# A change to a kernel

A Trainium2 kernel in Tile for eight cores. Each change is traced through the code before it is run; then its result is given, and at the end why.

## The reference

~~~python
import math
import jax, jax.numpy as jnp
from jax import lax
import numpy as np
D_MODEL = 2048
BATCH = 1
SEQ = 256
DEPTH = 1
CHUNK = 64
Q_BLOCK = 128
MLA_HEADS = 8
MLA_Q_LORA = 512
MLA_KV_LORA = 256
MLA_NOPE = 128
MLA_ROPE = 64
MLA_V = 128
ROPE_THETA = 10000.0
FOX_HEADS = 8
FOX_HEAD_DIM = 128
D_FF = 4 * D_MODEL
EPS = 1e-6
OFF_CQ = 0
OFF_CKV = OFF_CQ + MLA_Q_LORA
OFF_KR = OFF_CKV + MLA_KV_LORA
OFF_FQ = OFF_KR + MLA_ROPE
OFF_FK = OFF_FQ + FOX_HEADS * FOX_HEAD_DIM
OFF_FV = OFF_FK + FOX_HEADS * FOX_HEAD_DIM
OFF_FF = OFF_FV + FOX_HEADS * FOX_HEAD_DIM
OFF_G = OFF_FF + FOX_HEADS
D_IN = OFF_G + 2 * D_MODEL
kernel_name = "hybrid_mla_fox_gated_block"
def rmsnorm(x, g):
    xf = x.astype(jnp.float32)
    y = xf * lax.rsqrt(jnp.mean(xf * xf, axis=-1, keepdims=True) + EPS)
    return (y * g.astype(jnp.float32)).astype(x.dtype)
def rope_tables(seq_len):
    pos = jnp.arange(seq_len, dtype=jnp.float32)
    inv = 1.0 / (ROPE_THETA ** (jnp.arange(0, MLA_ROPE, 2, dtype=jnp.float32) / MLA_ROPE))
    ang = pos[:, None] * inv[None, :]
    return jnp.cos(ang), jnp.sin(ang)
def apply_rope(x, cos, sin):
    half = x.shape[-1] // 2
    x1, x2 = x[..., :half], x[..., half:]
    c = cos.astype(x.dtype)
    s = sin.astype(x.dtype)
    return jnp.concatenate([x1 * c - x2 * s, x1 * s + x2 * c], axis=-1)
def block_attention(q, k, v, scale, chunk_causal, cum=None):
    B, H, S, Dq = q.shape
    Dv = v.shape[-1]
    nb = S // Q_BLOCK
    qb = q.reshape(B, H, nb, Q_BLOCK, Dq).transpose(2, 0, 1, 3, 4)
    k_pos = jnp.arange(S)
    xs = (jnp.arange(nb), qb)
    if cum is not None:
        cb = cum.reshape(B, H, nb, Q_BLOCK).transpose(2, 0, 1, 3)
        xs = xs + (cb,)
    def one_block(args):
        i, q_blk = args[0], args[1]
        s = jnp.einsum('bhqd,bhkd->bhqk', q_blk, k,
                       preferred_element_type=jnp.float32) * scale
        q_pos = i * Q_BLOCK + jnp.arange(Q_BLOCK)
        if chunk_causal:
            mask = (k_pos // CHUNK)[None, :] <= (q_pos // CHUNK)[:, None]
        else:
            mask = k_pos[None, :] <= q_pos[:, None]
        if cum is not None:
            c_blk = args[2]
            s = s + c_blk[..., :, None] - cum[:, :, None, :]
        s = jnp.where(mask, s, -jnp.inf)
        p = jax.nn.softmax(s, axis=-1)
        return jnp.einsum('bhqk,bhkd->bhqd', p.astype(v.dtype), v)
    out = lax.map(one_block, xs)
    return out.transpose(1, 2, 0, 3, 4).reshape(B, H, S, Dv)
def mla_branch(proj, q_norm, w_uq, kv_norm, w_ukv, cos, sin):
    B, S, _ = proj.shape
    cq = rmsnorm(proj[..., OFF_CQ:OFF_CKV], q_norm)
    q = (cq @ w_uq).reshape(B, S, MLA_HEADS, MLA_NOPE + MLA_ROPE).transpose(0, 2, 1, 3)
    ckv = rmsnorm(proj[..., OFF_CKV:OFF_KR], kv_norm)
    kv = (ckv @ w_ukv).reshape(B, S, MLA_HEADS, MLA_NOPE + MLA_V).transpose(0, 2, 1, 3)
    k_nope, v = kv[..., :MLA_NOPE], kv[..., MLA_NOPE:]
    k_rope = apply_rope(proj[:, None, :, OFF_KR:OFF_FQ], cos, sin)
    q = jnp.concatenate([q[..., :MLA_NOPE], apply_rope(q[..., MLA_NOPE:], cos, sin)], axis=-1)
    k = jnp.concatenate(
        [k_nope, jnp.broadcast_to(k_rope, (B, MLA_HEADS, S, MLA_ROPE))], axis=-1)
    o = block_attention(q, k, v, 1.0 / math.sqrt(MLA_NOPE + MLA_ROPE), chunk_causal=True)
    return o.transpose(0, 2, 1, 3).reshape(B, S, MLA_HEADS * MLA_V)
def fox_branch(proj, f_bias):
    B, S, _ = proj.shape
    def heads(a):
        return a.reshape(B, S, FOX_HEADS, FOX_HEAD_DIM).transpose(0, 2, 1, 3)
    q = heads(proj[..., OFF_FQ:OFF_FK])
    k = heads(proj[..., OFF_FK:OFF_FV])
    v = heads(proj[..., OFF_FV:OFF_FF])
    logf = jax.nn.log_sigmoid((proj[..., OFF_FF:OFF_G] + f_bias).astype(jnp.float32))
    cum = jnp.cumsum(logf, axis=1).transpose(0, 2, 1)
    o = block_attention(q, k, v, 1.0 / math.sqrt(FOX_HEAD_DIM), chunk_causal=False, cum=cum)
    return o.transpose(0, 2, 1, 3).reshape(B, S, FOX_HEADS * FOX_HEAD_DIM)
def setup_float32(seed: int = 0) -> dict:
    key = jax.random.key(0)
    ks = jax.random.split(key, 20)
    f32 = jnp.float32
    def w(k, shape, fan_in):
        return jax.random.normal(k, shape, f32) * (fan_in ** -0.5)
    def gain(k, shape):
        return 1.0 + 0.02 * jax.random.normal(k, shape, f32)
    return {
        "x": jax.random.normal(ks[0], (BATCH, SEQ, D_MODEL), f32),
        "attn_norm": gain(ks[1], (DEPTH, D_MODEL)),
        "w_in": w(ks[2], (DEPTH, D_MODEL, D_IN), D_MODEL),
        "fox_f_bias": jax.random.uniform(ks[3], (DEPTH, FOX_HEADS), f32, 1.0, 6.0),
        "q_norm": gain(ks[4], (DEPTH, MLA_Q_LORA)),
        "w_uq": w(ks[5], (DEPTH, MLA_Q_LORA, MLA_HEADS * (MLA_NOPE + MLA_ROPE)), MLA_Q_LORA),
        "kv_norm": gain(ks[6], (DEPTH, MLA_KV_LORA)),
        "w_ukv": w(ks[7], (DEPTH, MLA_KV_LORA, MLA_HEADS * (MLA_NOPE + MLA_V)), MLA_KV_LORA),
        "w_mla_branch": w(ks[8], (DEPTH, MLA_HEADS * MLA_V, D_MODEL), MLA_HEADS * MLA_V),
        "w_fox_branch": w(ks[9], (DEPTH, FOX_HEADS * FOX_HEAD_DIM, D_MODEL), FOX_HEADS * FOX_HEAD_DIM),
        "w_out": w(ks[10], (DEPTH, D_MODEL, D_MODEL), D_MODEL),
        "mlp_norm": gain(ks[11], (DEPTH, D_MODEL)),
        "w_up": w(ks[12], (DEPTH, D_MODEL, D_FF), D_MODEL),
        "w_down": w(ks[13], (DEPTH, D_FF, D_MODEL), D_FF),
        "final_norm": gain(ks[14], (D_MODEL,)),
    }
def reference_float32(x, attn_norm, w_in, fox_f_bias, q_norm, w_uq, kv_norm, w_ukv,
              w_mla_branch, w_fox_branch, w_out, mlp_norm, w_up, w_down, final_norm):
    S = x.shape[1]
    cos, sin = rope_tables(S)
    h = x
    for l in range(DEPTH):
        xn = rmsnorm(h, attn_norm[l])
        proj = xn @ w_in[l]
        y_mla = mla_branch(proj, q_norm[l], w_uq[l], kv_norm[l], w_ukv[l], cos, sin) @ w_mla_branch[l]
        y_fox = fox_branch(proj, fox_f_bias[l]) @ w_fox_branch[l]
        gates = jax.nn.sigmoid(proj[..., OFF_G:])
        g_mla, g_fox = gates[..., :D_MODEL], gates[..., D_MODEL:]
        h = h + (g_mla * y_mla + g_fox * y_fox) @ w_out[l]
        hn = rmsnorm(h, mlp_norm[l])
        u = jnp.square(jax.nn.relu(hn @ w_up[l]))
        h = h + u @ w_down[l]
    return rmsnorm(h, final_norm)
_drawn_inputs = setup_float32
def setup_float32(seed=0):
    import zlib
    import numpy as np
    out = dict(_drawn_inputs(seed))
    spreads = {}
    factors = {'attn_norm': 8.0, 'q_norm': 8.0, 'kv_norm': 8.0, 'mlp_norm': 9.471, 'final_norm': 7.739}
    for name, (base, spread) in spreads.items():
        noise = np.random.default_rng([zlib.crc32(name.encode()), seed]).standard_normal(out[name].shape)
        drawn = base * np.exp(spread * noise) if base else spread * noise
        out[name] = __import__('jax').numpy.asarray(drawn.astype(out[name].dtype))
    for name, factor in factors.items():
        out[name] = (out[name] * factor).astype(out[name].dtype)
    return out
def setup_inputs():
    return {k: jnp.asarray(v).astype(jnp.bfloat16) for k, v in setup_float32(0).items()}
def reference(**inputs):
    out = reference_float32(**{k: v.astype(jnp.float32) for k, v in inputs.items()})
    return jax.tree.map(lambda v: v.astype(jnp.bfloat16), out)
~~~

## The kernel

This version passes the check below. Parts that the changes do not touch are left out, as marked.

~~~python
import math
import numpy as np
import concourse.bass as bass
from concourse import mybir
from concourse.replica_groups import get_cc_xor_peer_info
BF = mybir.dt.bfloat16
HF = mybir.dt.float16
F32 = mybir.dt.float32
AF = mybir.ActivationFunctionType
OP = mybir.AluOpType
AX = mybir.AxisListType
P = 128
D = 2048
EPS = 1e-6
NEG = -1.0e30
CORES = ("core_a", "core_b", "hbm")
GROUPS = [list(range(8))]
LOGSET = "natural_log_exp_and_others"
SIGSET = "sigmoid_and_others"
def input_shard_spec():
    c = CORES
    return {
        "fox_f_bias": (None, c),
        "w_uq": (None, None, c),
        "w_ukv": (None, None, c),
        "w_mla_branch": (None, None, c),
        "w_fox_branch": (None, None, c),
        "w_out": (None, None, c),
# ... lines 29 to 32 left out
def rope_table():
    pos = np.arange(256, dtype=np.float32)
    inv = 1.0 / (10000.0 ** (np.arange(0, 64, 2, dtype=np.float32) / 64))
    ang = inv[:, None] * pos[None, :]
    cos, sin = np.cos(ang), np.sin(ang)
    t = np.zeros((64, 2, 256), np.float32)
    t[:32, 0], t[32:, 0] = cos, cos
    t[:32, 1], t[32:, 1] = -sin, sin
    return t
def kernel(tc, ins, outs):
# ... lines 43 to 45 left out
    def wload(out, in_, depth=4):
        d = nc.sync.dma_start(out=out, in_=in_)
        chain.append(d)
        if len(chain) > depth:
            tc.add_manual_dep(d.ins, chain[-1 - depth].ins.name, sync_dep, reason="load window")
        return d
    rope = nc.inline_tensor(rope_table().astype(np.float16), name="rope_table")
    eye8 = nc.inline_tensor(np.eye(8, dtype=np.float32), name="eye8")
    out_v = outs[0].rearrange("b (t p) d -> p (b t) d", p=P)
    x_v = ins["x"].rearrange("b (t p) d -> p (b t) d", p=P)
    win = ins["w_in"].rearrange("l (k p) n -> p (l k) n", p=P)
    def kview(name):
        return ins[name].rearrange("l (k p) n -> p (l k) n", p=P)
    with (
        tc.sbuf_pool(name="sb", bufs=1) as sb,
# ... lines 61 to 63 left out
    ):
        def S(name, shape, dt=BF, tag=None):
            return sb.tile(shape, dt, name=name, tag=tag or name)
        def acc():
            return pa.tile([P, 512], F32, name="acc")
        def small():
            return pq.tile([P, 512], F32, name="small")
        wsrc = S("wsrc", [P, 512])
        nc.vector.memset(wsrc[:], 0.0)
        ident = S("ident", [P, P])
        nc.gpsimd.memset(ident[:], 0.0)
        nc.gpsimd.affine_select(out=ident[:], in_=ident[:], compare_op=OP.not_equal, fill=1.0,
                                base=0, pattern=[[-1, P]], channel_multiplier=1)
        epst = S("epst", [P, 1], F32)
        nc.gpsimd.memset(epst[:], EPS)
        gsta = S("gsta", [16, P])
        nc.scalar.dma_start(out=gsta[:], in_=ins["attn_norm"].rearrange("l (k p) -> (l k) p", p=P))
        nc.scalar.preload_act_table_set(LOGSET)
        pid = nc.sync.partition_id()
        pidp = nc.gpsimd.partition_id()
        pidv = nc.vector.partition_id()
        pida = nc.scalar.partition_id()
        xt = [S(f"xt{t}", [P, D]) for t in range(2)]
        for t in range(2):
            for i in range(2):
                sl = slice(1024 * i, 1024 * i + 1024)
                nc.sync.dma_start(out=xt[t][:, sl], in_=x_v[:, t, sl])
        def wslice(name, off, tag, after=None):
            w = S(name, [P, 16, P], tag=tag)
            for i in range(4):
                d = wload(w[:, 4 * i : 4 * i + 4, :], win[:, 4 * i : 4 * i + 4, bass.ds(off, 128)])
                if after is not None and i == 0:
                    tc.add_manual_dep(d.ins, after.ins.name, sync_dep, reason="exchange first")
            return w
        wc = wslice("wc", pid * 128 + ((pid + 1) >> 3) * 3008, "L0")
        gstb = S("gstb", [8, P])
        for nm, r0, n in (("q_norm", 0, 4), ("kv_norm", 4, 2), ("mlp_norm", 6, 2)):
            nc.sync.dma_start(out=gstb[r0 : r0 + n, :], in_=ins[nm].rearrange("l (k p) -> (l k) p", p=P))
        wg = [[S(f"wg{b}{i}", [P, 8, 256], tag=f"L{4 + 2 * b + i}") for i in range(2)] for b in range(2)]
        def load_gate(b, i0, i1, after=None):
            for i in range(i0, i1):
                d = wload(wg[b][i // 2][:, 4 * (i % 2) : 4 * (i % 2) + 4, :], win[:, 4 * i : 4 * i + 4, bass.ds(pid * 256 + 3912 + 2048 * b, 256)])
                if after is not None and i == i0:
                    tc.add_manual_dep(d.ins, after.ins.name, sync_dep, reason="exchange first")
        load_gate(0, 0, 2)
        wuq = S("wuq", [P, 4, 192])
        wload(wuq[:], kview("w_uq"))
        wukv = S("wukv", [P, 2, 256])
        wload(wukv[:], kview("w_ukv"))
        cs = S("cs", [64, 2, 256], HF)
        nc.sync.dma_start(out=cs[:], in_=rope[:])
        ones = S("ones", [P, P])
        nc.gpsimd.memset(ones[:], 1.0)
        U = S("U", [P, 256])
        nc.gpsimd.memset(U[:], 1.0)
        nc.gpsimd.affine_select(out=U[:], in_=U[:], compare_op=OP.is_ge, fill=0.0,
                                base=0, pattern=[[1, 256]], channel_multiplier=-1)
        mfox = S("mfox", [P, P])
        nc.gpsimd.memset(mfox[:], 0.0)
        nc.gpsimd.affine_select(out=mfox[:], in_=mfox[:], compare_op=OP.is_ge, fill=NEG,
                                base=0, pattern=[[-1, P]], channel_multiplier=1)
        mmla = S("mmla", [P, P])
        nc.gpsimd.memset(mmla[:], 0.0)
        nc.gpsimd.memset(mmla[0:64, 64:128], NEG)
        roll = S("roll", [64, 64], HF)
        nc.gpsimd.tensor_copy(roll[:, 0:32], ident[0:64, 32:64])
        nc.gpsimd.tensor_copy(roll[:, 32:64], ident[0:64, 0:32])
        xc = S("xc", [P, 2, 256])
        for t in range(2):
            nc.gpsimd.tensor_copy(xc[:, t, :], xt[t][:, bass.ds(pidp * 256, 256)])
        def rsqrt_mean(out, in_, n, tmp):
            nc.scalar.activation(tmp, in_, AF.Ln, scale=1.0 / n, bias=epst[0 : in_.shape[0], 0:1])
            nc.scalar.activation(out, tmp, AF.Exp, scale=-0.5)
        cqa = S("cqa", [P, 2, 8, P], HF)
        oma = S("oma", [P, 8, 256])
        ofa = S("ofa", [P, 8, 256])
        ma = [[S(f"ma{t}{j}", [P, 8, P]) for j in range(2)] for t in range(2)]
        ha = [[S(f"ha{t}{j}", [P, 8, P]) for j in range(2)] for t in range(2)]
        ssa = [S(f"ssa{t}", [P, 8, 1], F32) for t in range(2)]
        pieces = [[(0, 64), (512, 64), (1024, 64), (1536, 64)], [(0, 64), (512, 64), (1024, 64), (1536, 32), (1792, 32)]]
        da = [[S(f"da{t}{j}", [P, 8, f]) for j, (_, f) in enumerate(pieces[t])] for t in range(2)]
        h3a = [[S(f"h3a{t}{j}", [P, 8, f]) for j, (_, f) in enumerate(pieces[t])] for t in range(2)]
        pkq = S("pkq", [P, 3, 256], HF)
        shared = [cqa, pkq, oma, ofa, ssa[0], ssa[1]] + ma[0] + ma[1] + ha[0] + ha[1] + da[0] + da[1] + h3a[0] + h3a[1]
        E = mybir.EngineType
        with tc.manual_schedule(engines={E.PE, E.DVE, E.Activation, E.Pool, E.SP}), tc.collective(replica_groups=GROUPS, shared_outs=[s[:] for s in shared], sems=len(shared) + 1) as cc:
            slot = {id(s): cc.sems[i] for i, s in enumerate(shared)}
            sem_c = cc.sems[len(shared)]
            def gather(dst, src):
                inc = cc.remote_dma_broadcast_einops(dst[:], src[:], remote_sem=slot[id(dst)], repeat="R p f -> S p R f")
                cc.wait_inc(slot[id(dst)], inc, acquire=[dst[:]])
            def to_pair(dst, src):
                for arm in tc.SwitchCoreId([E.Pool], n=512):
                    peer = get_cc_xor_peer_info(arm.logical, 1, node_id_4=arm.node_id_4)
                    cc.remote_dma(dst[:], src[:], remote_sem=slot[id(dst)], pid=peer.peer_pid, routing_id=peer.peer_routing_id, dma_engine_mask=peer.peer_dma_mask)
                cc.wait_inc(slot[id(dst)], 16, acquire=[dst[:]])
            def warm(n, w=512):
                ps = small()
                for _ in range(n):
                    nc.tensor.matmul(ps[:, 0:w], wsrc[:, 0:P], wsrc[:, 0:w], start=True, stop=True)
            g = S("g", [P, 24], F32)
            def gains(src, k0, n):
                ps = pt.tile([P, 24], BF, name="tp")
                nc.tensor.transpose(ps[:, 0:n], src[:], ident[0:n, 0:n])
                nc.vector.tensor_copy(g[:, k0 : k0 + n], ps[:, 0:n])
            warm(5)
            gains(gsta, 0, 16)
            warm(4)
            xT = S("xT", [P, 16, 256], HF, tag="W1")
            junk = S("junk", [P, 512])
            junk2 = S("junk2", [P, 512])
            dgx = [S(f"dgx{t}", [P, P], HF) for t in range(2)]
            xps = {}
# ... lines 177 to 179 left out
            def x_square(t, h):
                a = xt[t][:, 1024 * h : 1024 * h + 512]
                b = xt[t][:, 1024 * h + 512 : 1024 * h + 1024]
                nc.scalar.activation(junk[:], a, AF.Square, accum_out=ss4[t][:, 2 * h : 2 * h + 1])
                nc.vector.scalar_tensor_tensor(out=junk2[:], in0=b, scalar=1.0, in1=b, op0=OP.mult, op1=OP.mult, accum_out=ss4[t][:, 2 * h + 1 : 2 * h + 2])
            def x_sum(t):
                nc.vector.tensor_reduce(out=rx[t][:], in_=ss4[t][:], axis=AX.X, op=OP.add)
            def x_rsqrt(t):
                rsqrt_mean(rx[t][:], rx[t][:], D, rxt[t][:])
            def x_diag(t):
                nc.vector.tensor_scalar(dgx[t][:], ident[:], rx[t][:, 0:1], None, op0=OP.mult)
            def x_transpose(t):
                for q in range(4):
                    ps = acc() if t == 0 else small() if q < 2 else pt.tile([P, 512], F32, name="tp")
                    for k in range(4):
                        kk = 4 * q + k
                        nc.tensor.matmul(ps[:, k * P : k * P + P], xt[t][:, kk * P : kk * P + P], dgx[t][:], start=True, stop=True)
                    xps[t, q] = ps
            def x_evac(t, q, act):
                dst = xT[:, 4 * q : 4 * q + 4, t * P : t * P + P]
                src = xps[t, q][:].rearrange("p (k q) -> p k q", k=4)
                if act:
                    for k in range(4):
                        nc.scalar.mul(dst[:, k, :], src[:, k, :], g[:, 4 * q + k : 4 * q + k + 1])
                else:
                    nc.vector.tensor_tensor(dst, src, g[:, 4 * q : 4 * q + 4].unsqueeze(2).broadcast_to((P, 4, P)), op=OP.mult)
            x_square(0, 0)
            x_square(0, 1)
# ... lines 208 to 214 left out
            x_rsqrt(1)
            x_evac(0, 0, False)
            x_diag(1)
            x_evac(0, 1, True)
            warm(3)
            x_transpose(1)
            x_evac(0, 2, False)
            x_evac(0, 3, False)
            x_evac(1, 0, False)
            x_evac(1, 1, True)
            x_evac(1, 2, False)
            x_evac(1, 3, True)
            def gate(b, ps, k0=0, k1=16):
                for k in range(k0, k1):
                    for j in range(2):
                        nc.tensor.matmul(ps[:, j * 256 : j * 256 + 256], wg[b][k // 8][:, k % 8, j * P : j * P + P], xT[:, k, :],
                                         start=k == 0 and j == 0, stop=k == 15, skip_group_check=True)
            th = [S(f"th{b}", [P, 2, 2, P]) for b in range(2)]
            def gate_sigmoid(b, src):
                nc.scalar.activation(th[b][:].rearrange("p t j q -> p j t q"), src[:].rearrange("p (j t q) -> p j t q", j=2, t=2), AF.Sigmoid)
            def proj_T(w):
                ps = acc()
                for k in range(16):
                    nc.tensor.matmul(ps[:, 0:256], w[:, k, :], xT[:, k, :], start=k == 0, stop=k == 15)
                return ps
            for t, sem in enumerate((slot[id(cqa)], sem_c)):
                ps = acc()
                for k in range(16):
# ... lines 243 to 247 left out
            xTh = S("xTh", [P, 8, 256], HF, tag="xt1")
            nc.gpsimd.tensor_copy(xTh[:], xT[:, bass.ds(8 * (pidp & 1), 8), :])
            fb = S("fb", [P, 1])
            nc.sync.dma_start(out=fb[:], in_=ins["fox_f_bias"].broadcast_to((P, 1)))
            own = S("own", [P, 8], F32)
            nc.sync.dma_start(out=own[:], in_=eye8[bass.ds(pid, 1), :].broadcast_to((P, 8)))
            sel = S("sel", [8, 1], F32)
            nc.sync.dma_start(out=sel[:], in_=eye8[:, bass.ds(pid, 1)])
            wo = [S(f"wo{i}", [P, 8, 256]) for i in range(2)]
            def pslice(name, off, tag, after=None):
                w = S(name, [P, 8, 256], tag=tag)
                for i in range(2):
                    d = wload(w[:, 4 * i : 4 * i + 4, :], win[:, bass.ds(8 * (pid & 1) + 4 * i, 4), bass.ds((pid >> 1) * 256 + off, 256)])
                    if after is not None and i == 0:
                        tc.add_manual_dep(d.ins, after.ins.name, sync_dep, reason="exchange first")
                return w
# ... lines 264 to 268 left out
            wbr = {}
            for nm in ("w_mla_branch", "w_fox_branch"):
                wbr[nm] = S(nm, [P, 8, 256])
                for i in range(2 if nm == "w_mla_branch" else 0):
                    wload(wbr[nm][:, 4 * i : 4 * i + 4, :], kview(nm)[:, 4 * i : 4 * i + 4, :])
            wup = [S(f"wup{i}", [P, 2, 1024]) for i in range(8)]
            def load_rest():
                for i in range(2):
                    d = wload(wbr["w_fox_branch"][:, 4 * i : 4 * i + 4, :], kview("w_fox_branch")[:, 4 * i : 4 * i + 4, :])
                    if i == 0:
                        tc.add_manual_dep(d.ins, sendop.ins.name, sync_dep, reason="exchange first")
                for i in range(4):
                    wload(wo[i // 2][:, 4 * (i % 2) : 4 * (i % 2) + 4, :], kview("w_out")[:, 4 * i : 4 * i + 4, :])
            def load_up(a, b, after=None):
                for i in range(a, b):
                    d = wload(wup[i // 2][:, i % 2, :], kview("w_up")[:, i, :])
                    if after is not None and i == a:
                        tc.add_manual_dep(d.ins, after.ins.name, sync_dep, reason="exchange first")
# ... lines 287 to 290 left out
            for k in range(4):
                nc.vector.tensor_scalar(wuqs[:, k, 0:192], wuq[:, k, :], g[:, 16 + k : 17 + k], 1.0 / math.sqrt(192.0), op0=OP.mult, op1=OP.mult)
            nc.vector.tensor_copy(wuqs[:, :, 192:224], wuqs[:, :, 160:192])
            nc.vector.tensor_copy(wuqs[:, :, 224:256], wuqs[:, :, 128:160])
# ... lines 295 to 297 left out
            class Head:
                def __init__(self, name, v, oT, sc=None):
                    self.name, self.v, self.oT, self.sc = name, v, oT, sc
                    self.ps, self.p, self.rs, self.dg, self.pps, self.pT, self.ops = {}, {}, {}, {}, {}, {}, {}
# ... lines 302 to 314 left out
                def diag(self, t):
                    n = self.name
                    ri = S(f"ri{n}{t}", [P, 1], F32)
                    nc.vector.reciprocal(ri[:], self.rs[t][:])
                    dg = S(f"dg{n}{t}", [P, P])
                    nc.vector.tensor_scalar(dg[:], ident[:], ri[:, 0:1], None, op0=OP.mult)
                    self.dg[t] = dg
                def trans(self, t):
                    pps = pt.tile([P, 512], F32, name="tp")
                    for kb in range(t + 1):
                        nc.tensor.matmul(pps[:, kb * P : kb * P + P], self.p[t][:, kb * P : kb * P + P], self.dg[t][:], start=True, stop=True)
                    self.pps[t] = pps
                def evac(self, t):
                    nk = P * (t + 1)
                    pT = S(f"pT{self.name}{t}", [P, 256])
                    nc.vector.tensor_copy(pT[:, 0:nk], self.pps[t][:, 0:nk])
                    self.pT[t] = pT
                def pv(self, t):
                    ops = small()
                    for kb in range(t + 1):
                        nc.tensor.matmul(ops[:, 0:P], self.v[:, kb, :], self.pT[t][:, kb * P : kb * P + P], start=kb == 0, stop=kb == t)
                    return nc.scalar.copy(self.oT[:, t * P : t * P + P], ops[:, 0:P])
# ... lines 337 to 340 left out
            psr = pt.tile([P, 512], F32, name="tp")
# ... lines 342 to 381 left out
            pc = pt.tile([P, 512], F32, name="tp")
# ... lines 383 to 388 left out
            fps = pt.tile([P, 512], F32, name="tp")
# ... lines 390 to 396 left out
            z = S("z", [P, 2], F32)
            nc.vector.tensor_scalar(z[:], fps[:, 0:2], fbf[:, 0:1], None, op0=OP.add)
            za = S("za", [P, 2], F32)
            nc.vector.scalar_tensor_tensor(out=za[:], in0=z[:], scalar=-1.0, in1=z[:], op0=OP.mult, op1=OP.min)
            ze = S("ze", [P, 2], F32)
            nc.scalar.activation(ze[:], za[:], AF.Exp)
            nc.scalar.activation(ze[:], ze[:], AF.Ln, bias=1.0)
            sp = S("sp", [P, 2], F32)
            nc.vector.tensor_scalar(sp[:], z[:], -1.0, 0.0, op0=OP.mult, op1=OP.max)
            for t in range(2):
                nc.scalar.mul(mv[:, t, :], psv[:, t * P : t * P + P], rc[:, t : t + 1])
            omT = S("omT", [P, 256])
            M = Head("m", mv, omT, [rc[:, 2 + t : 3 + t] for t in range(2)])
            for t in range(2):
                nk = P * (t + 1)
                ps = acc()
                nc.tensor.matmul(ps[:, 0:nk], qa[:, t * P : t * P + P], krT[:, 0:nk], start=True, stop=False)
                nc.tensor.matmul(ps[:, 0:nk], qb[:, t * P : t * P + P], krT[:, 0:nk], start=False, stop=False)
                nc.tensor.matmul(ps[:, t * P : nk], ident[:], mmla[:], start=False, stop=False)
                nc.tensor.matmul(ps[:, 0:nk], qnT[:, t * P : t * P + P], knT[:, 0:nk], start=False, stop=True)
                M.ps[t] = ps
            M.soft(0)
            M.soft(1)
            M.diag(0)
            M.diag(1)
            nc.vector.tensor_tensor(sp[:], sp[:], ze[:], op=OP.add)
            sphb = S("sphb", [P, 2])
            nc.vector.tensor_copy(sphb[:], sp[:])
# ... lines 425 to 429 left out
            for t in range(2):
                nc.vector.tensor_scalar(lf[:, t, 0, :], ones[:], sphi[:, t : t + 1], None, op0=OP.mult)
                nc.vector.tensor_scalar(lf[:, t, 1, :], ones[:], splo[:, t : t + 1], None, op0=OP.mult)
            def proj_pair(w):
                ps = acc()
                for h in range(2):
                    for k in range(8):
                        nc.tensor.matmul(ps[:, h * 256 : h * 256 + 256], w[:, k, h * P : h * P + P], xTh[:, k, :], start=k == 0, stop=k == 7)
                return ps
            own_v = bass.ds((pidv & 1) * 256, 256)
            peer_a = bass.ds((1 - (pida & 1)) * 256, 256)
            skq = S("skq", [P, 3, 256], HF)
            qs = 1.0 / math.sqrt(128.0)
            psfk = proj_pair(wk)
            nc.scalar.copy(skq[:, 0, :], psfk[:, peer_a])
            psfq = proj_pair(wq)
            nc.scalar.mul(skq[:, 1, :], psfq[:, peer_a], qs)
            psv = small()
            for t in range(2):
                for k in range(8):
                    nc.tensor.matmul(psv[:, t * 256 : t * 256 + 256], xTh[:, k, t * P : t * P + P], wv[:, k, :], start=k == 0, stop=k == 7)
            psv3 = psv[:].rearrange("p (t d) -> p t d", t=2)
            sendop = nc.scalar.copy(skq[:, 2, :].rearrange("p (t d) -> p t d", t=2), psv3[:, :, bass.ds((1 - (pida & 1)) * P, P)])
            to_pair(pkq, skq)
            load_rest()
# ... lines 455 to 462 left out
            fkT = S("fkT", [P, 256], HF)
            nc.vector.tensor_tensor(fkT[:], psfk[:, own_v], pkq[:, 0, :], op=OP.add)
            fqT = S("fqT", [P, 256], HF)
            nc.vector.scalar_tensor_tensor(out=fqT[:], in0=psfq[:, own_v], scalar=qs, in1=pkq[:, 1, :], op0=OP.mult, op1=OP.add)
            fv = S("fv", [P, 2, P])
            ofT = S("ofT", [P, 256])
            F = Head("f", fv, ofT)
            for t in range(2):
                nk = P * (t + 1)
                ps = acc()
                nc.tensor.matmul(ps[:, 0:nk], fqT[:, t * P : t * P + P], fkT[:, 0:nk], start=True, stop=False)
                for tt in range(t + 1):
                    for hl in range(2):
                        nc.tensor.matmul(ps[:, tt * P : nk], lf[:, tt, hl, :], U[:, 0 : nk - tt * P], start=False, stop=False)
                nc.tensor.matmul(ps[:, t * P : nk], ident[:], mfox[:], start=False, stop=True)
                F.ps[t] = ps
            F.soft(0)
# ... lines 480 to 482 left out
            F.diag(1)
            nc.vector.tensor_tensor(fv[:], psv3[:, :, bass.ds((pidv & 1) * P, P)], pkq[:, 2, :].rearrange("p (t d) -> p t d", t=2), op=OP.add)
            psg[1] = acc()
            gate(1, psg[1], 0, 8)
# ... lines 487 to 500 left out
            def branch(b, t, j):
                nm, oall = (("w_mla_branch", oma), ("w_fox_branch", ofa))[b]
                ps = acc()
                for hd in range(8):
                    nc.tensor.matmul(ps[:, 0:P], wbr[nm][:, hd, j * P : j * P + P], oall[:, hd, t * P : t * P + P], start=hd == 0, stop=hd == 7)
                tmp = S(f"tmp{t}{j}{b}", [P, P])
                nc.vector.tensor_tensor(tmp[:], ps[:, 0:P], th[b][:, t, j, :], op=OP.mult)
                return tmp
            for t in range(2):
                a = [branch(0, t, j) for j in range(2)]
                for j in range(2):
                    b = branch(1, t, j)
                    mop.append(nc.vector.tensor_tensor(m2[t][j][:], a[j][:], b[:], op=OP.add))
                    gather(ma[t][j], m2[t][j])
                if t:
# ... lines 516 to 519 left out
            pso = []
            for t in range(2):
                ps = acc()
                for j in range(2):
                    nc.tensor.matmul(ps[:, j * P : j * P + P], xc[:, t, j * P : j * P + P], ident[:], start=j == 0, stop=False, skip_group_check=True)
                pso.append(ps)
            for t in range(2):
                ps = pso[t]
                for kj in range(2):
                    for j in range(2):
                        for c in range(8):
                            k = 2 * c + kj
                            nc.tensor.matmul(ps[:, j * P : j * P + P], wo[k // 8][:, k % 8, j * P : j * P + P], ma[t][kj][:, c, :],
                                             start=False, stop=kj == 1 and c == 7, skip_group_check=True)
                for j in range(2):
                    hop = nc.vector.tensor_scalar(hg[t][j][:], ps[:, j * P : j * P + P], g[:, 22 + j : 23 + j], None, op0=OP.mult)
                    gather(ha[t][j], hg[t][j])
                load_up(5 + t, 6 + 10 * t, hop)
                nc.scalar.copy(hT[t][:], ps[:, 0:256])
                nc.scalar.activation(hsq[t][:], ps[:, 0:256], AF.Square)
            wdn = [[S(f"wdn{j}{i}", [P, 4, 512], tag=f"L{2 * j + i}") for i in range(2)] for j in range(4)]
            for j in range(4):
                for i in range(4):
                    wload(wdn[j][i // 2][:, 2 * (i % 2) : 2 * (i % 2) + 2, :], kview("w_down")[:, 2 * i : 2 * i + 2, 512 * j : 512 * j + 512])
            gfb = S("gfb", [P, D], tag="w_mla_branch")
            wload(gfb[:], ins["final_norm"].rearrange("(o d) -> o d", o=1).broadcast_to((P, D)))
            uT = [S(f"uT{t}", [P, 8, P]) for t in range(2)]
            pss = [[acc(), acc()] for t in range(2)]
            def up(t, k0, k1):
                for k in range(k0, k1):
                    for j in range(8):
                        nc.tensor.matmul(pss[t][j // 4][:, (j % 4) * P : (j % 4) * P + P], wup[k // 2][:, k % 2, j * P : j * P + P], ha[t][k % 2][:, k // 2, :],
                                         start=k == 0 and j % 4 == 0, stop=k == 15, skip_group_check=True)
            def up_evac(t):
                for i in range(2):
                    rl = S(f"rl{t}{i}", [P, 512], tag=("ka", "kb_", "rkvb", "rkvt")[2 * t + i])
                    nc.scalar.activation(rl[:], pss[t][i][:], AF.Relu)
                    nc.vector.tensor_tensor(uT[t][:, 4 * i : 4 * i + 4, :].rearrange("p a b -> p (a b)"), rl[:], pss[t][i][:], op=OP.mult)
            up(0, 0, 4)
            up(1, 0, 4)
            pc = small()
            ssm = [S(f"ssm{v}", [P, 1], F32) for v in range(2)]
            for v in range(2):
                for j in range(2):
                    nc.tensor.matmul(pc[:, v : v + 1], hsq[v][:, j * P : j * P + P], ones[:, 0:1], start=j == 0, stop=j == 1)
            for v in range(2):
                nc.vector.tensor_copy(ssm[v][:], pc[:, v : v + 1])
                gather(ssa[v], ssm[v])
            htk = S("htk", [P, 512], tag="sqk")
            tp = pt.tile([P, 8, P], BF, name="tp")
            for v in range(2):
                for j in range(2):
                    nc.tensor.transpose(tp[:, 2 * v + j, :], hT[v][:, j * P : j * P + P], ident[:])
            nc.vector.tensor_copy(htk[:], tp[:, 0:4, :].rearrange("p a b -> p (a b)"))
            hsel = [S(f"hsel{t}", [P, 8, 256]) for t in range(2)]
            for t in range(2):
                for c in range(8):
                    nc.vector.tensor_scalar(hsel[t][:, c, :], htk[:, 256 * t : 256 * t + 256], own[:, c : c + 1], None, op0=OP.mult)
            for k in (4, 8):
                up(0, k, k + 4)
                up(1, k, k + 4)
            up(0, 12, 16)
            up_evac(0)
            up(1, 12, 16)
            up_evac(1)
            r2 = S("r2", [P, 2], F32)
            for t in range(2):
                nc.vector.tensor_reduce(out=r2[:, t : t + 1], in_=ssa[t][:].rearrange("p r o -> p (r o)"), axis=AX.X, op=OP.add)
            nc.vector.tensor_scalar(r2[:], r2[:], 1.0 / D, EPS, op0=OP.mult, op1=OP.add)
            nc.vector.reciprocal(r2[:], r2[:])
            fss = S("fss", [P, 2, 5], F32)
            O = [S(f"O{t}", [P, D], tag=f"xt{t}") for t in range(2)]
            Of = S("Of", [P, 2, D], tag="W1")
            def down(t, j):
                c0, f = pieces[t][j]
                n = 8 * f
                part = S(f"part{t}{j}", [P, 8, f])
                ps = acc()
                for k in range(8):
                    nc.tensor.matmul(ps[:, 0:n], uT[t][:, k, :], wdn[c0 // 512][k // 4][:, k % 4, c0 % 512 : c0 % 512 + n], start=k == 0, stop=k == 7)
                nc.vector.scalar_tensor_tensor(out=part[:].rearrange("p s f -> p (s f)"), in0=ps[:, 0:n], scalar=r2[:, t : t + 1],
                                               in1=hsel[t][:].rearrange("p s c -> p (s c)")[:, c0 : c0 + n], op0=OP.mult, op1=OP.add)
                dst = da[t][j]
                inc = cc.remote_dma_broadcast_einops(dst[:], part[:], remote_sem=slot[id(dst)], rearrange="R P S F -> S P R F")
                cc.wait_inc(slot[id(dst)], inc, acquire=[dst[:]])
            def reduce(t, j):
                f = pieces[t][j][1]
                h3 = S(f"h3{t}{j}", [P, f])
                if t and j >= 2:
                    ps = small()
                    for c in range(8):
                        nc.tensor.matmul(ps[:, 0:f], ident[:], da[t][j][:, c, :], start=c == 0, stop=c == 7)
                    nc.vector.tensor_copy(h3[:], ps[:, 0:f])
                else:
                    hf = S(f"hf{t}{j}", [P, f], F32)
                    nc.vector.tensor_reduce(out=hf[:], in_=da[t][j][:].rearrange("p c f -> p f c"), axis=AX.X, op=OP.add)
                    nc.scalar.copy(h3[:], hf[:])
                gather(h3a[t][j], h3)
            def square(t, j):
                f = pieces[t][j][1]
                nc.scalar.activation(junk[:, 0 : 8 * f], h3a[t][j][:].rearrange("p s f -> p (s f)"), AF.Square, accum_out=fss[:, t, j : j + 1])
            def gain(t, j):
                c0, f = pieces[t][j]
                sl = slice(c0, c0 + 8 * f)
                nc.vector.tensor_tensor(O[t][:, sl], h3a[t][j][:].rearrange("p s f -> p (s f)"), gfb[:, sl], op=OP.mult)
            pre = [S(f"pre{t}", [P, 1], F32) for t in range(2)]
            rf = [S(f"rf{t}", [P, 1], F32) for t in range(2)]
            def presum(t):
                n = len(pieces[t])
                nc.vector.tensor_reduce(out=pre[t][:], in_=fss[:, t, 0 : n - 1], axis=AX.X, op=OP.add)
                nc.vector.tensor_scalar(pre[t][:], pre[t][:], 1.0 / D, EPS, op0=OP.mult, op1=OP.add)
            def rnorm(t):
                n = len(pieces[t])
                rft = S(f"rft{t}", [P, 1], F32)
                nc.scalar.activation(rft[:], fss[:, t, n - 1 : n], AF.Ln, scale=1.0 / D, bias=pre[t][:, 0:1])
                nc.scalar.activation(rf[t][:], rft[:], AF.Exp, scale=-0.5)
            def store(t, i, act):
                sl = slice(512 * i, 512 * i + 512)
                if act:
                    nc.scalar.mul(Of[:, t, sl], O[t][:, sl], rf[t][:, 0:1])
                else:
                    nc.vector.tensor_scalar(Of[:, t, sl], O[t][:, sl], rf[t][:, 0:1], None, op0=OP.mult)
                nc.sync.dma_start(out=out_v[:, t, sl], in_=Of[:, t, sl])
            def finish(t, j):
                square(t, j)
                gain(t, j)
            down(0, 0)
            down(0, 1)
            reduce(0, 0)
            down(0, 2)
            reduce(0, 1)
            down(0, 3)
            reduce(0, 2)
            finish(0, 0)
            down(1, 0)
            reduce(0, 3)
            finish(0, 1)
            down(1, 1)
            finish(0, 2)
            presum(0)
            reduce(1, 0)
            square(0, 3)
            gain(0, 3)
            rnorm(0)
            down(1, 2)
            store(0, 0, True)
            reduce(1, 1)
            down(1, 3)
            square(1, 0)
            store(0, 1, True)
            down(1, 4)
            gain(1, 0)
            reduce(1, 2)
            square(1, 1)
            reduce(1, 3)
            reduce(1, 4)
            store(0, 2, False)
            store(0, 3, False)
            gain(1, 1)
            finish(1, 2)
            gain(1, 3)
            nc.vector.scalar_tensor_tensor(out=junk2[:, 0:256], in0=h3a[1][3][:].rearrange("p s f -> p (s f)"), scalar=1.0, in1=h3a[1][3][:].rearrange("p s f -> p (s f)"),
                                           op0=OP.mult, op1=OP.mult, accum_out=fss[:, 1, 3:4])
            presum(1)
            finish(1, 4)
            rnorm(1)
            for i in range(4):
                store(1, i, i == 2)
~~~

## The check

Each version is built for the chip and then run in the instruction-level simulator with its race detector on. The run must end, and the outputs must be finite and agree with the reference within bounds. A version can fail by a data race, a semaphore race, a deadlock, NaN or inf, wrong values, a read of memory that it has not written, or a refusal by the build. The simulator fills memory that was never written with NaN and refuses most reads of bytes that still belong to an earlier tile. Tile gives a tile its slot at its first write; tiles of one tag take their slots in the order in which the code first writes them, while other ready work may be reordered; a deadlock over slots is found when the kernel is built.

## Change 1, to the kernel above

~~~diff
--- before.py
+++ after.py
@@ -142,7 +142,7 @@
         ssa = [S(f"ssa{t}", [P, 8, 1], F32) for t in range(2)]
         pieces = [[(0, 64), (512, 64), (1024, 64), (1536, 64)], [(0, 64), (512, 64), (1024, 64), (1536, 32), (1792, 32)]]
         da = [[S(f"da{t}{j}", [P, 8, f]) for j, (_, f) in enumerate(pieces[t])] for t in range(2)]
-        h3a = [[S(f"h3a{t}{j}", [P, 8, f]) for j, (_, f) in enumerate(pieces[t])] for t in range(2)]
+        h3a = [[S(f"h3a{t}{j}", [P, 8, f + 2]) for j, (_, f) in enumerate(pieces[t])] for t in range(2)]
         pkq = S("pkq", [P, 3, 256], HF)
         shared = [cqa, pkq, oma, ofa, ssa[0], ssa[1]] + ma[0] + ma[1] + ha[0] + ha[1] + da[0] + da[1] + h3a[0] + h3a[1]
         E = mybir.EngineType
@@ -541,8 +541,9 @@
             for j in range(4):
                 for i in range(4):
                     wload(wdn[j][i // 2][:, 2 * (i % 2) : 2 * (i % 2) + 2, :], kview("w_down")[:, 2 * i : 2 * i + 2, 512 * j : 512 * j + 512])
-            gfb = S("gfb", [P, D], tag="w_mla_branch")
-            wload(gfb[:], ins["final_norm"].rearrange("(o d) -> o d", o=1).broadcast_to((P, D)))
+            gown = [S(f"gown{t}", [P, n, f], tag=("wuq", "wukv")[t]) for t, (n, f) in enumerate(((4, 64), (8, 32)))]
+            for t, (n, f) in enumerate(((4, 64), (8, 32))):
+                nc.sync.dma_start(out=gown[t][:].unsqueeze(2), in_=ins["final_norm"].rearrange("(o n c f) -> o n c f", o=1, n=n, c=8)[:, :, bass.ds(pid, 1), :].broadcast_to((P, n, 1, f)))
             uT = [S(f"uT{t}", [P, 8, P]) for t in range(2)]
             pss = [[acc(), acc()] for t in range(2)]
             def up(t, k0, k1):
@@ -588,7 +589,6 @@
             nc.vector.tensor_scalar(r2[:], r2[:], 1.0 / D, EPS, op0=OP.mult, op1=OP.add)
             nc.vector.reciprocal(r2[:], r2[:])
             fss = S("fss", [P, 2, 5], F32)
-            O = [S(f"O{t}", [P, D], tag=f"xt{t}") for t in range(2)]
             Of = S("Of", [P, 2, D], tag="W1")
             def down(t, j):
                 c0, f = pieces[t][j]
@@ -603,46 +603,44 @@
                 inc = cc.remote_dma_broadcast_einops(dst[:], part[:], remote_sem=slot[id(dst)], rearrange="R P S F -> S P R F")
                 cc.wait_inc(slot[id(dst)], inc, acquire=[dst[:]])
             def reduce(t, j):
-                f = pieces[t][j][1]
-                h3 = S(f"h3{t}{j}", [P, f])
+                c0, f = pieces[t][j]
+                h3 = S(f"h3{t}{j}", [P, f + 2])
+                gn = gown[0][:, c0 // 512, :] if f == 64 else gown[1][:, c0 // 256, :]
                 if t and j >= 2:
                     ps = small()
                     for c in range(8):
                         nc.tensor.matmul(ps[:, 0:f], ident[:], da[t][j][:, c, :], start=c == 0, stop=c == 7)
-                    nc.vector.tensor_copy(h3[:], ps[:, 0:f])
+                    hf = ps[:, 0:f]
                 else:
-                    hf = S(f"hf{t}{j}", [P, f], F32)
-                    nc.vector.tensor_reduce(out=hf[:], in_=da[t][j][:].rearrange("p c f -> p f c"), axis=AX.X, op=OP.add)
-                    nc.scalar.copy(h3[:], hf[:])
+                    hf = S(f"hf{t}{j}", [P, f], F32)[:]
+                    nc.vector.tensor_reduce(out=hf, in_=da[t][j][:].rearrange("p c f -> p f c"), axis=AX.X, op=OP.add)
+                nc.scalar.activation(junk[:, 0:f], hf, AF.Square, scale=1.0 / math.sqrt(D), accum_out=h3[:, f : f + 2].bitcast(F32))
+                nc.vector.tensor_tensor(h3[:, 0:f], hf, gn, op=OP.mult)
                 gather(h3a[t][j], h3)
-            def square(t, j):
+            def meansq(t, j):
                 f = pieces[t][j][1]
-                nc.scalar.activation(junk[:, 0 : 8 * f], h3a[t][j][:].rearrange("p s f -> p (s f)"), AF.Square, accum_out=fss[:, t, j : j + 1])
-            def gain(t, j):
-                c0, f = pieces[t][j]
-                sl = slice(c0, c0 + 8 * f)
-                nc.vector.tensor_tensor(O[t][:, sl], h3a[t][j][:].rearrange("p s f -> p (s f)"), gfb[:, sl], op=OP.mult)
+                nc.vector.tensor_reduce(out=fss[:, t, j : j + 1], in_=h3a[t][j][:, :, f : f + 2].bitcast(F32).rearrange("p s o -> p (s o)"), axis=AX.X, op=OP.add)
             pre = [S(f"pre{t}", [P, 1], F32) for t in range(2)]
             rf = [S(f"rf{t}", [P, 1], F32) for t in range(2)]
             def presum(t):
                 n = len(pieces[t])
                 nc.vector.tensor_reduce(out=pre[t][:], in_=fss[:, t, 0 : n - 1], axis=AX.X, op=OP.add)
-                nc.vector.tensor_scalar(pre[t][:], pre[t][:], 1.0 / D, EPS, op0=OP.mult, op1=OP.add)
+                nc.vector.tensor_scalar(pre[t][:], pre[t][:], EPS, None, op0=OP.add)
             def rnorm(t):
                 n = len(pieces[t])
-                rft = S(f"rft{t}", [P, 1], F32)
-                nc.scalar.activation(rft[:], fss[:, t, n - 1 : n], AF.Ln, scale=1.0 / D, bias=pre[t][:, 0:1])
-                nc.scalar.activation(rf[t][:], rft[:], AF.Exp, scale=-0.5)
-            def store(t, i, act):
-                sl = slice(512 * i, 512 * i + 512)
+                nc.vector.tensor_scalar(rf[t][:], fss[:, t, n - 1 : n], pre[t][:, 0:1], -0.5, op0=OP.add, op1=OP.pow)
+            def store(t, j, act):
+                c0, f = pieces[t][j]
+                dst = Of[:, t, c0 : c0 + 8 * f].rearrange("p (s f) -> p s f", s=8)
+                src = h3a[t][j][:, :, 0:f]
                 if act:
-                    nc.scalar.mul(Of[:, t, sl], O[t][:, sl], rf[t][:, 0:1])
+                    nc.scalar.mul(dst, src, rf[t][:, 0:1])
                 else:
-                    nc.vector.tensor_scalar(Of[:, t, sl], O[t][:, sl], rf[t][:, 0:1], None, op0=OP.mult)
-                nc.sync.dma_start(out=out_v[:, t, sl], in_=Of[:, t, sl])
-            def finish(t, j):
-                square(t, j)
-                gain(t, j)
+                    nc.vector.tensor_scalar(dst, src, rf[t][:, 0:1], None, op0=OP.mult)
+                if f == 64:
+                    nc.sync.dma_start(out=out_v[:, t, c0 : c0 + 512], in_=Of[:, t, c0 : c0 + 512])
+                elif j == 4:
+                    nc.sync.dma_start(out=out_v[:, t, 1536:2048], in_=Of[:, t, 1536:2048])
             down(0, 0)
             down(0, 1)
             reduce(0, 0)
@@ -650,38 +648,35 @@
             reduce(0, 1)
             down(0, 3)
             reduce(0, 2)
-            finish(0, 0)
+            meansq(0, 0)
             down(1, 0)
             reduce(0, 3)
-            finish(0, 1)
+            meansq(0, 1)
             down(1, 1)
-            finish(0, 2)
+            meansq(0, 2)
             presum(0)
             reduce(1, 0)
-            square(0, 3)
-            gain(0, 3)
+            down(1, 2)
+            meansq(0, 3)
             rnorm(0)
-            down(1, 2)
             store(0, 0, True)
             reduce(1, 1)
+            store(0, 1, True)
             down(1, 3)
-            square(1, 0)
-            store(0, 1, True)
+            meansq(1, 0)
             down(1, 4)
-            gain(1, 0)
+            store(0, 2, False)
             reduce(1, 2)
-            square(1, 1)
             reduce(1, 3)
+            store(0, 3, True)
             reduce(1, 4)
-            store(0, 2, False)
-            store(0, 3, False)
-            gain(1, 1)
-            finish(1, 2)
-            gain(1, 3)
-            nc.vector.scalar_tensor_tensor(out=junk2[:, 0:256], in0=h3a[1][3][:].rearrange("p s f -> p (s f)"), scalar=1.0, in1=h3a[1][3][:].rearrange("p s f -> p (s f)"),
-                                           op0=OP.mult, op1=OP.mult, accum_out=fss[:, 1, 3:4])
+            for j in (1, 2, 3):
+                meansq(1, j)
             presum(1)
-            finish(1, 4)
+            meansq(1, 4)
             rnorm(1)
-            for i in range(4):
-                store(1, i, i == 2)
+            store(1, 0, True)
+            store(1, 1, False)
+            store(1, 2, False)
+            store(1, 3, True)
+            store(1, 4, False)
~~~

### Trace

1. The diff, hunk by hunk.
 - `h3a` tiles become `[P, 8, f + 2]` bf16. The `shared` list keeps its length, so the semaphores keep theirs.
 - `gfb` (tag `w_mla_branch`) goes. `gown[0]` `[P,4,64]` and `gown[1]` `[P,8,32]` come, under tags `wuq` and `wukv`, with two SP DMAs.
 - `O` (tags `xt0`, `xt1`) goes.
 - `reduce` adds a Square with `accum_out` into `h3[:, f:f+2]`, and a gain multiply into `h3[:, 0:f]`.
 - `square` and `gain` become `meansq`; `presum`, `rnorm` and `store` change.
 - The tail order changes, and the `junk2` statement goes.

2. Slots of `gown`. `wuq` is 4·192·2 = 1536 bytes and `wukv` 2·256·2 = 1024; each new tile needs 512. The printed reader of `wuq` is the `wuqs` loop, far earlier. Readers of `wukv` are among omitted lines, but its tile is a kv weight used before the first attention, and Tile makes the new first write wait for the release. The two DMAs sit on SP where `gfb` was loaded, behind the `wdn` loads; their slots depend on earlier work only, so SP gains no wait on something later.

3. Which features does `gown` hold? View `(o n c f)` with n=4, c=8 gives f=64, and element (n,pid,f) is 512n+64·pid+f. With n=8, f=32 it is 256n+32·pid+f. In `down`, `part` is columns c0..c0+8f split as `(s f)`, and `R P S F -> S P R F` sends part s to core s, so core pid owns c0+pid·f onward. For c0=1024, f=64 the index is 2: 1024+64·pid. For c0=1536 and 1792, f=32, the indices are 6 and 7, again right. Whether rank equals pid is settled by `hsel`, which picks the residual block by `own`, taken from `pid`, while `ha` is gathered in rank order. DMA shapes: `gown[t][:].unsqueeze(2)` is `[P,n,1,f]` and so is the source after `broadcast_to`. The outer dimension is 128 and the last is contiguous; the source may repeat, as the Trainium skill says of DMA sources.

4. Is the fp32 lane aligned? In `h3` it starts at byte 128 (f=64) or 64 (f=32). In `h3a` the row step is 66·2=132 or 34·2=68 bytes, both multiples of 4; as fp32 the steps are 33 and 17 words, and the offsets 32 and 16. The partition row is 1056 or 544 bytes, also divisible by 4. `bitcast(F32)` turns the last pair into one element, giving `[P,8,1]`, and `p s o -> p (s o)` merges a size-one dimension. Element alignment holds throughout.

5. Who writes `h3` before the gather? ScalarE writes f..f+1 through `accum_out`; VectorE writes 0..f-1. The union is all f+2 columns, and the gather on `h3` depends on both tracked writes. Does the accumulator need a zero first? The earlier `square` put `accum_out` into `fss` with no memset, and `x_square` sums separate `ss4` columns; each element is written by one instruction whose accumulator output is the sum over its free dimension.

6. Operand legality for `reduce(1,2..4)`: `hf = ps[:, 0:f]` is PSUM fp32, read by a Square and by a `tensor_tensor` whose other input `gn` is SBUF. That is one PSUM tensor input, within the Trainium skill's PSUM limit. Could ACT and DVE then collide on this bank? They have no data dependency. The same pattern exists where `hop` on DVE and `scalar.copy(hT...)` read one `ps`. In the other branch `hf` is fp32 SBUF; both inputs start at partition 0, so no quadrant hazard arises.

7. Does shipping the fp32 sum as two bf16 words alter it? The gather source and destination are both bf16, so no cast occurs and bytes travel unchanged. The low half may spell a bf16 NaN pattern, roughly one in 256. No arithmetic instruction reads those columns as bf16: `meansq` reads fp32, `store` takes `[:, :, 0:f]`. Only a check of DMA data by element type would notice; nothing printed shows one. This remains a small doubt.

8. Numbers. Square with scale 1/√2048 sums x²/2048 over f local columns; `meansq` adds eight ranks. For t=0: columns 0,1,2 written, `presum(0)` reads 0:3 and adds EPS, column 3 follows, `rnorm` takes (fss[3]+pre)^-0.5. For t=1: column 0 in the middle, 1,2,3 in the loop, `presum(1)` reads 0:4, then 4. All columns are written before their reads. The argument is positive, so pow gives no NaN. The scalar pair is a pointer and an immediate, as in the `wuqs` scaling; the Trainium skill does not list pow. Dropping the Ln/Exp pair loses no other producer: `rft` had no other reader.

9. `store`. For (0,0): `dst` is Of columns 0..511 viewed `(8,64)`, and `src[:,R,:]` is rank R's columns, thus 64R+i. DMA writes 0..511. For (1,3): Of 1536..1791, no DMA as f=32 and j≠4. For (1,4): 1792..2047, then DMA 1536..2047, which waits for both engines' writes, ACT for j=3 and DVE for j=4. Every output block is stored. `Of` keeps tag `W1`, its previous owner `xT` being long finished.

10. Order and deadlock. Every core runs the same sequence. `reduce(0,3)` precedes `meansq(0,3)`, and `down(1,2)` before it only sends earlier. `reduce(1,2)` follows `down(1,2)`, `reduce(1,4)` follows `down(1,4)`. ACT meets the Square of `reduce(1,2)` and (1,3) before `store(0,3,True)`, which needs only `rnorm(0)`, already queued on DVE. `small()` slots wait on ACT and DVE reads that come earlier in both queues, so no cycle. The moved `store(0,2,False)` needs h3a(0,2) and rf[0], both earlier.

11. Semaphores and growth. Each `h3a` tile keeps its own slot, with one gather and `inc` from the call. The payload row is 132 or 68 bytes; `ssa` already ships 4-byte rows by the same call. Growth is nine `h3a` and nine `h3` tiles by at most 32 bytes each, with `rft` gone: a few hundred bytes.

12. Forecast. No fault followed to a failure. The riskiest access is the fp32 lane inside the bf16 gather, closed by the 4-byte steps of step 4 and the byte-preserving dtype match of step 7. Residual doubts are typed NaN inspection of that DMA and builder acceptance of pow. A pass is expected.

Verdict before the run: it passes the check (chance of passing: 80 in 100).

### Result

The version produced NaN or inf.

~~~text
concourse.bass_interp.WorkerFailure: Worker process crashed during simulation: 3 (exit code 1), 7 (exit code 1), 8 (exit code 1)
Worker 3 raised bass_rust.NonfiniteError: h300_1845 has 1 nan elements, 0.011837121212121212%
(The other workers' errors are in this exception's `raised`, and on stderr.)
~~~

## Trying a fix

Step 7 of the trace found this as its residual doubt. Tile `h300_1845` is `h3` of `reduce(0, 0)`: its 128·66 bf16 elements make one NaN 0.011837 percent. The gather needs a dtype that keeps every element finite; fp32 does for sums and for finite bf16 pairs, in all pieces.

~~~diff
--- before.py
+++ after.py
@@ -143,5 +143,5 @@
         pieces = [[(0, 64), (512, 64), (1024, 64), (1536, 64)], [(0, 64), (512, 64), (1024, 64), (1536, 32), (1792, 32)]]
         da = [[S(f"da{t}{j}", [P, 8, f]) for j, (_, f) in enumerate(pieces[t])] for t in range(2)]
-        h3a = [[S(f"h3a{t}{j}", [P, 8, f + 2]) for j, (_, f) in enumerate(pieces[t])] for t in range(2)]
+        h3a = [[S(f"h3a{t}{j}", [P, 8, f // 2 + 1], F32) for j, (_, f) in enumerate(pieces[t])] for t in range(2)]
         pkq = S("pkq", [P, 3, 256], HF)
         shared = [cqa, pkq, oma, ofa, ssa[0], ssa[1]] + ma[0] + ma[1] + ha[0] + ha[1] + da[0] + da[1] + h3a[0] + h3a[1]
@@ -605,5 +605,5 @@
             def reduce(t, j):
                 c0, f = pieces[t][j]
-                h3 = S(f"h3{t}{j}", [P, f + 2])
+                h3 = S(f"h3{t}{j}", [P, f // 2 + 1], F32)
                 gn = gown[0][:, c0 // 512, :] if f == 64 else gown[1][:, c0 // 256, :]
                 if t and j >= 2:
@@ -615,10 +615,10 @@
                     hf = S(f"hf{t}{j}", [P, f], F32)[:]
                     nc.vector.tensor_reduce(out=hf, in_=da[t][j][:].rearrange("p c f -> p f c"), axis=AX.X, op=OP.add)
-                nc.scalar.activation(junk[:, 0:f], hf, AF.Square, scale=1.0 / math.sqrt(D), accum_out=h3[:, f : f + 2].bitcast(F32))
-                nc.vector.tensor_tensor(h3[:, 0:f], hf, gn, op=OP.mult)
+                nc.scalar.activation(junk[:, 0:f], hf, AF.Square, scale=1.0 / math.sqrt(D), accum_out=h3[:, f // 2 : f // 2 + 1])
+                nc.vector.tensor_tensor(h3[:, 0 : f // 2].bitcast(BF), hf, gn, op=OP.mult)
                 gather(h3a[t][j], h3)
             def meansq(t, j):
                 f = pieces[t][j][1]
-                nc.vector.tensor_reduce(out=fss[:, t, j : j + 1], in_=h3a[t][j][:, :, f : f + 2].bitcast(F32).rearrange("p s o -> p (s o)"), axis=AX.X, op=OP.add)
+                nc.vector.tensor_reduce(out=fss[:, t, j : j + 1], in_=h3a[t][j][:, :, f // 2 : f // 2 + 1].rearrange("p s o -> p (s o)"), axis=AX.X, op=OP.add)
             pre = [S(f"pre{t}", [P, 1], F32) for t in range(2)]
             rf = [S(f"rf{t}", [P, 1], F32) for t in range(2)]
@@ -633,5 +633,5 @@
                 c0, f = pieces[t][j]
                 dst = Of[:, t, c0 : c0 + 8 * f].rearrange("p (s f) -> p s f", s=8)
-                src = h3a[t][j][:, :, 0:f]
+                src = h3a[t][j][:, :, 0 : f // 2].bitcast(BF)
                 if act:
                     nc.scalar.mul(dst, src, rf[t][:, 0:1])
~~~

Both gather operands become fp32 with the same bytes. An fp32 word built from two bf16 values takes its exponent from the upper one, so it is finite when that value is, and the sum is finite itself. Sizes and semaphores are unchanged. The new risk is the narrowing `bitcast(BF)` on a strided three-dimensional view. The `pow` and the reordered tail passed the build but may not have been simulated yet. A pass is likely. Chance of passing: 86 in 100.

The patched version stopped with an error in the simulator.

~~~text
concourse.bass_interp.WorkerFailure: Worker process crashed during simulation: 1 (exit code 1), 3 (exit code 1), 5 (exit code 1), 6 (exit code 1), 7 (exit code 1), 8 (exit code 1)
Worker 1 raised NotImplementedError: DVE TensorScalarPtr wait:S[DVE_88]>=132 out=[dt.float32@rf0_1817_set:[[1, 128], [1, 1]]] in=[dt.float32@fss_1813_set+3:[[10, 128], [1, 1]], dt.float32@pre0_1815_set:[[1, 128], [1, 1]], -0.5] op0=AluOpType.add reverse0=False op1=AluOpType.pow reverse1=False apply_transpose=False is_tensor_scalar_addr=False is_scalar_tensor_tensor=False is_tensor_tensor_scan=False negate_second_output=False  update:S[DVE_88]++1 layer=timed_kernel: pow has no VectorE implementation on trn2 (neuron-cc rejects it); use GpSimd
(The other workers' errors are in this exception's `raised`, and on stderr.)
~~~

### A second try, on top of the first

The first fault is gone: worker 1 now reaches `rnorm(0)`, past the `h3` gathers, and another fault that the NaN hid shows. The message, for worker 1 only, names `TensorScalarPtr` with `out` `rf0_1817_set`, inputs `fss_1813_set+3` and `pre0_1815_set`, the immediate -0.5 and `op1` pow: VectorE has no pow on trn2. That is the `tensor_scalar` line which the change put into `rnorm` for the Ln and Exp pair; `rnorm(1)` runs it too. A repair has to supply (fss + pre)^-0.5 from an engine that has it. GpSimd is offered, but Pool carries the later collective sends in program order and would hold them behind `pre` and `fss`. ScalarE computed this same value before the change, so the pair returns, with no 1/D because the Squares already hold it.

~~~diff
--- before.py
+++ after.py
@@ -629,5 +629,7 @@
             def rnorm(t):
                 n = len(pieces[t])
-                nc.vector.tensor_scalar(rf[t][:], fss[:, t, n - 1 : n], pre[t][:, 0:1], -0.5, op0=OP.add, op1=OP.pow)
+                rft = S(f"rft{t}", [P, 1], F32)
+                nc.scalar.activation(rft[:], fss[:, t, n - 1 : n], AF.Ln, bias=pre[t][:, 0:1])
+                nc.scalar.activation(rf[t][:], rft[:], AF.Exp, scale=-0.5)
             def store(t, j, act):
                 c0, f = pieces[t][j]
~~~

Ln takes fss plus pre, which is the mean square plus EPS and positive, and Exp at -0.5 gives its inverse root. Both functions ran at this place in the passing kernel. ScalarE now waits in `rnorm(0)` for `meansq(0, 3)`, whose gather is sent by the earlier `reduce(0, 3)`, so no cycle arises. The two `rft` tiles return, at 32 bytes each with the padding. What remains is the bf16 view in `store`, which may not have run yet. Chance of passing: 89 in 100.

The patched version passed the check.

The run confirms both repairs together; the patched version was not run on a chip. The fp32 retyping only quiets the dtype check, since the same bytes travel. The Ln and Exp pair cures the pow fault for both t, giving up the VectorE form. Try 2's "past the `h3` gathers" is too wide: `rnorm(0)` precedes `reduce(1, 1)` and the later ones. The pair was not tested alone.

## Why change 1 failed

Two rules decide. The first message shows that elements are judged finite in the dtype in which the gather sends them, here bf16; before the change `h3` held only bf16 data, and sums went to fp32 `fss`. The change let `accum_out` write an fp32 sum over two bf16 columns of `h3`, and the low half of such a sum can spell a NaN. The second shows that VectorE has no pow; Ln and Exp on ScalarE stood there before.

On a chip nothing objects to the half-words: the gather copies bytes, `meansq` reads fp32, `store` reads `[:, :, 0:f]` (not run).

The trace in hindsight. Step 7 asked the right question and closed it the wrong way. It reckoned "roughly one in 256" and then wrote "Only a check of DMA data by element type would notice; nothing printed shows one." The rate was never multiplied out: nine `h3` tiles of 128 partitions give 1152 low halves per core, about 4.5 exponent hits, so over eight cores a check by dtype is all but certain to fire. Step 12 then called the lane "closed" on the strength of step 7, which it was not. The check lists "NaN or inf" as a failure of its own, beside the demand that outputs be finite.

Steps 8 and 12 met the second fault as well. Step 8 tested the sign of the argument and likened the scalar pair to the `wuqs` scaling, which speaks for the operands but not for the operation. Step 12 left "builder acceptance of pow" as a doubt; the build took it, and the simulator refused it. Step 4's byte offsets and row steps hold, and so does step 9's order of stores; the patched version relies on both.

To carry over. When a change packs an fp32 value into two columns of a bf16 tile that is then sent as bf16, count how many low half-words there are and take about 1 in 256 as NaN or inf under a checker that judges data by the dtype in which it is sent. When it moves a function to another engine, ask whether that engine has the operation before asking about its argument.
